# A change to a kernel

A Trainium2 kernel in raw Bass. Each change is traced through the code before it is run; then its result is given, and at the end why.

## The inputs

From the reference program:

~~~python
D_MODEL = 2048
BATCH = 1
SEQ = 512
DEPTH = 2
N_A_LAYERS = DEPTH // 2
N_B_LAYERS = DEPTH - N_A_LAYERS
S5_WIDTH = D_MODEL
S5_GROUP = 16
S5_GROUPS = S5_WIDTH // S5_GROUP
S5_STATE = 64
DT_MIN = 1e-3
DT_MAX = 1e-1
FOX_HEAD_DIM = 128
FOX_HEADS = D_MODEL // FOX_HEAD_DIM
FOX_WIDTH = FOX_HEADS * FOX_HEAD_DIM
Q_BLOCK = 128
RMS_EPS = 1e-6
NEG_INF = -1e30
F32 = jnp.float32
DEPTH_2 = 1
HEAD_DIM = 64
ATT_WIDTH = 1024
RWKV_WIDTH = 1024
MIX_WIDTH = ATT_WIDTH + RWKV_WIDTH
N_ATT_HEADS = ATT_WIDTH // HEAD_DIM
N_RWKV_HEADS = RWKV_WIDTH // HEAD_DIM
DIL_PATTERNS = ((128, 1), (512, 4), (2048, 16))
ATT_BLOCK = 128
ROPE_THETA = 10000.0
DECAY_LORA = 64
AAA_LORA = 64
GATE_LORA = 160
NORM_EPS = 1e-5
LNX_EPS = 64e-5
SHIFT_WIDTH = 3 * RWKV_WIDTH + DECAY_LORA + AAA_LORA + GATE_LORA
IN_WIDTH = 4 * ATT_WIDTH + SHIFT_WIDTH + RWKV_WIDTH
_first_inputs = second_inputs
_narrow_inputs = second_inputs
_drawn_inputs = setup_inputs
def setup_inputs(seed=0):
    out = dict(first_inputs(seed))
    for name, value in second_inputs(seed + 1).items():
        if name != "x":
            out[name + "_2"] = value
    return out
def setup_inputs(seed=0):
    import zlib
    import numpy as np
    out = dict(_drawn_inputs(seed))
    spreads = {}
    factors = {'s5_a_re': 8.0, 's5_b_glu': 5.726}
    for name, (base, spread) in spreads.items():
        noise = np.random.default_rng([zlib.crc32(name.encode()), seed]).standard_normal(out[name].shape)
        drawn = base * np.exp(spread * noise) if base else spread * noise
        out[name] = __import__('jax').numpy.asarray(drawn.astype(out[name].dtype))
    for name, factor in factors.items():
        out[name] = (out[name] * factor).astype(out[name].dtype)
    return out
~~~

## The kernel

This version passes the check below. Parts that the changes do not touch are left out, as marked.

~~~python
import math
from contextlib import ExitStack
import numpy as np
import concourse.bass as bass
from concourse import mybir
F32 = mybir.dt.float32
F32R = mybir.dt.float32r
I32 = mybir.dt.int32
ALU = mybir.AluOpType
ACT = mybir.ActivationFunctionType
AX = mybir.AxisListType
P = 128
T = 512
# ... lines 14 to 16 left out
L = 8
NCH = T // L
# ... lines 19 to 30 left out
N_B = 212
N_W2 = 216
N_TILES = 228
NBK = 7
# ... lines 35 to 49 left out
def program(nc, a):
    ctx = ExitStack()
    with ctx:
        def sb(name, shape, dt=F32):
# ... lines 54 to 62 left out
        g2 = sb("g2", [P, KT * T])
# ... lines 64 to 70 left out
        bank = ctx.enter_context(nc.psum_tensor("bank", [P, 8, 512], F32))
# ... lines 72 to 92 left out
        def k_range(n):
            if isinstance(n, int) and N_B <= n < N_W2:
                return range(0, NBK)
            if isinstance(n, int) and N_W2 <= n < N_W2 + 4:
                return range(NBK, KT)
# ... lines 98 to 106 left out
        def w_load(sp, n, slot, last=False):
            c = columns(n)
            late = last or isinstance(n, int) and n >= N_W2
            of = a["wall"][n + (N_B - N_W2) if late else n]
            sp.dma_start(wraw[:, slot, c], of[:, c]).then_inc(w_in[slot], 16)
        def w_load_next(sp, n, slot, last=False):
# ... lines 113 to 120 left out
        def make_lo(pool, n, slot, part=slice(None)):
            pool.wait_ge(w_hi, n + 1)
            for c in pieces(n)[part]:
                ins = pool.tensor_tensor(wlo[:, slot, c], wraw[:, slot, c], whi[:, slot, c].bitcast(F32), ALU.subtract)
            if part.stop is None:
# ... lines 126 to 156 left out
        m |= cut(g2, [("pr", SG * 9), ("pi", SG * 9), ("crq", SG), ("ciq", SG), ("r8", SG), ("m8", SG),
# ... lines 158 to 160 left out
        m |= cut(wk, [("ta", 1152), ("kst", 1024), ("ua", 512), ("ub", 512), ("ugb", 512), ("ph", 512),
                      ("t1", 512), ("t2", 512), ("hs", 512), ("yg", 512), ("kk", NCH)])
        PW = 3 * SP_
        pre = cut(g2[:, 2816:6272], [(f"v{i}", PW) for i in range(18)])
        et_all = wk[:, 4224:5248].rearrange("p (s r n) -> p s r n", s=L, r=2)
        par = g2[:, 6272:6272 + 3 * PW].rearrange("p (i n) -> p i n", i=3)
# ... lines 167 to 211 left out
        y_in = [sem(f"y_in{i}") for i in range(4)]
# ... lines 213 to 221 left out
        def col(base, k):
            if isinstance(k, int):
                return base[:, k * T:(k + 1) * T]
            return base[:, bass.ts(k, T)]
# ... lines 226 to 331 left out
        def turn(d, link, x, u, im, re):
            a_, b_ = slice(0, SP_), slice(SP_, P)
            t2, sn = halves(m["t2"]), halves(sinb[u])
            d.tensor_tensor(ps_t, x, halves(cosb[u]), ALU.mult)
            d.scalar_tensor_tensor(t2[a_], x[b_], re, sn[b_], ALU.mult, ALU.mult)
            link(d.scalar_tensor_tensor(t2[b_], x[a_], im, sn[a_], ALU.mult, ALU.mult))
        def dve_step(d, link, j, u, h, lo, hi):
# ... lines 339 to 342 left out
            if lo >= 2 and hi <= 17:
# ... lines 344 to 349 left out
                link(d.tensor_tensor(ps_t, ps_t, halves(m["t2"]), ALU.add))
# ... lines 351 to 355 left out
                d.tensor_tensor(halves(m["t1"]), ps_t, halves(m["t2"]), ALU.add).then_inc(hcs, 1)
# ... lines 357 to 400 left out
        def y_quarters(pe, phase, tt, q1_, ug_, hc):
            begun = set()
            for part in range(2):
                for g, half, i, q, r, rows, outs in quarters(phase):
                    at, of = i * NCH, g * NCH
                    start = phase == 0 and (half, q) not in begun
                    stop = phase == 1 and part == 1 and i == GT // 2 - 1
                    if part == 0 and (q >= r or phase == 0):
                        pe.matmul(ps_y[outs, half, at:at + NCH], tt[rows, g * P + q * SP_:g * P + (q + 1) * SP_],
                                  ug_[rows, of:of + NCH], start=start, stop=False)
                        begun.add((half, q))
                    if part == 1:
                        c = g * 144 + SC + q * SP_
                        ins = pe.matmul(ps_y[outs, half, at + 1:at + NCH], q1_[rows, c:c + SP_],
                                        hc[rows, of:of + NCH - 1], start=start, stop=stop)
                        begun.add((half, q))
            return ins
        def x_quarters(pe, phase, p_, ug_):
            for g, half, i, q, r, rows, outs in quarters(phase):
                ins = pe.matmul(ps_x[outs, half, i * NCH:(i + 1) * NCH], p_[rows, g * P + q * SP_:g * P + (q + 1) * SP_],
                                ug_[rows, g * NCH:(g + 1) * NCH], start=(phase == 0 and i == 0),
# ... lines 422 to 532 left out
        def steps(eng, step, link=None, per=0):
# ... lines 534 to 556 left out
        def in_bank(i, at=0, n=PW):
# ... lines 558 to 564 left out
        def power(d, link, outr, outi, inr, ini, mr, mi, t_, sign=ALU.subtract):
# ... lines 566 to 574 left out
        def state_powers(pool, link, ns):
            tmp = m["ta"][:, 0:256]
            for n in ns:
                mr, mi = (s_mr, s_mi) if n == 1 else s_sq[n // 4]
                to, of = slice(L - 2 * n, L - n), slice(L - n, L)
                power(pool, link, et_all[:, to, 0], et_all[:, to, 1], et_all[:, of, 0], et_all[:, of, 1],
# ... lines 581 to 585 left out
        def parameters(d, link):
# ... lines 587 to 621 left out
            for i, n in ((0, 1), (1, 1), (2, 2), (4, 4)):
                if i == 2:
                    z_scale(d, 2, 2, 0)
                of = slice(i + 1 - n, i + 1)
                to = slice(i + 1, i + 1 + n)
                power(d, link, pr3[:, :, to], pi3[:, :, to], pr3[:, :, of], pi3[:, :, of], bc(mr, 2, [P, SG, n]),
# ... lines 628 to 648 left out
        def split_hi(act, src, gain, base, square=None, after=None, landed=None, ks=range(KT), at=None):
            for k in ks:
                i = k if at is None else at(k)
                col = src[:, i * T:(i + 1) * T]
# ... lines 653 to 656 left out
                if gain is None:
                    act.activation(rhi[:, k, :], col, ACT.Copy).then_inc(r_hi, 1)
                else:
                    act.activation(rhi[:, k, :], col, ACT.Copy, scale=vec[:, gain + k:gain + k + 1]).then_inc(r_hi, 1)
                if square is not None:
                    sqb, sbase = square
                    wait(act, ssq, sbase + k - 1)
                    act.activation(sqb[k % 2], col, ACT.Square).then_inc(sq_f, 1)
        def split_lo(d, src, gain, base, square=None, ks=range(KT), at=None):
            for k in ks:
                i = k if at is None else at(k)
                col = src[:, i * T:(i + 1) * T]
                d.wait_ge(r_hi, base + k + 1)
                if gain is None:
                    d.tensor_tensor(rlo[:, k, :], col, rhi[:, k, :].bitcast(F32), ALU.subtract).then_inc(r_lo, 1)
                else:
                    d.scalar_tensor_tensor(rlo[:, k, :], col, vec[:, gain + k:gain + k + 1],
# ... lines 674 to 690 left out
        def norm_recip(d, link, which, out=None):
# ... lines 692 to 695 left out
        sg_f = [m["t1"], m["t2"]]
# ... lines 697 to 701 left out
        def vcol(base, k):
            return vec[:, base + k:base + k + 1] if isinstance(k, int) else vec[:, bass.ds(k + base, 1)]
        def tile_pairs(eng, n0, n1, body, link=None, per=0):
# ... lines 705 to 728 left out
        def y_load(sp, t):
            sp.dma_start(col(g1, y_at(t)).rearrange("c (s k) -> c s k", s=L), scr_y[t].rearrange("s c k -> c s k"))\
              .then_inc(y_in[t // 4], 16)
        def act_glu(act, n, u, h, j, more=True):
# ... lines 733 to 736 left out
            act.activation(sg_f[u], acc[u][:, :], ACT.Sigmoid, bias=vcol(V_BG, j)).then_inc(evac, 1)
        def dve_glu(d, link, n, u, h, j, y):
            d.wait_ge(evac, n + 3)
            link(d.tensor_tensor(sg_f[u], sg_f[u], col(g1, y), ALU.mult))
            d.tensor_tensor(col(g2, j), col(g2, j), sg_f[u], ALU.mult).then_inc(glu_m, 1)
        def act_out(act, n, u, h, j, gain, sbase, permuted, scaled=None):
            act_hi(act, n, u, h, scaled)
            act.wait_ge(gemm, n + 1)
            src, dst, sq = acc[u][:, :], col(g2, j), sqb[u]
# ... lines 746 to 751 left out
            act.activation(dst, src, ACT.Copy, scale=vcol(gain, j)).then_inc(evac, 1)
# ... lines 753 to 765 left out
        def residual_and_split(d, n, hbase, rgain, rbase):
            def scaled(k):
                d.tensor_tensor(banks[2 + k % 2], col(g2, k), banks[6], ALU.mult).then_inc(h_sc, 1)
            d.wait_ge(evac, n + 2)
            scaled(0)
            for k in range(KT):
                c = col(g1, k)
# ... lines 773 to 784 left out
        def split_rest(pool, rbase):
            pool.wait_ge(r_lo, rbase + K_DVE)
            for k in range(K_DVE, KT):
                pool.wait_ge(r_hi, rbase + k + 1)
                pool.tensor_tensor(rlo[:, k, :], col(g1, k), rhi[:, k, :].bitcast(F32), ALU.subtract).then_inc(r_lo, 1)
# ... lines 790 to 806 left out
        mf = cut(wk, [("kh", T), ("qh", T), ("vf", T), ("vt", T), ("zf", T), ("zs", T), ("nb", T), ("s", 1280),
# ... lines 808 to 910 left out
        def gate_out(d, h):
            d.wait_ge(f_o, h + 1)
            d.wait_ge(f_zs, h + 1)
            d.tensor_tensor(col(g2, h), banks[6][:, :], mf["zs"], ALU.mult).then_inc(f_g, 1)
# ... lines 915 to 920 left out
        def fox_silu(act, h):
            act.wait_ge(evac, 4 * h + (N_FOX + 6))
            wait(act, f_g, h)
            act.activation(mf["zs"], mf["zf"], ACT.Silu).then_inc(f_zs, 1)
# ... lines 925 to 1012 left out
        CH, NC_, NB = 64, T // 64, T // P
        LEV = 5
        w = cut(wk, [("mask2", P), ("lev", 7 * CH), ("blk", P), ("wa", T), ("sg0", T), ("sg1", T), ("lsl", 3 * P),
                     ("ex", 8), ("u", T + 2), ("r", T), ("k", T), ("v", T), ("zs", T), ("g", T)])
        w |= cut(g1, [("bonus", T), ("lw", T), ("a", T), ("lc", T), ("kk", T), ("t1", T), ("t2", T),
                      ("ar", 2 * T), ("bh", T), ("kh", T), ("bt", T), ("kt", T), ("vt", T), ("sh", T)])
        w["ys"], w["at"], w["rv"], w["wt"], w["uh"] = w["lw"], w["a"], w["kk"], w["t1"], w["t2"]
        HB = T // 2
        w |= cut(g2, [("ab0", T), ("ab1", T), ("ak0", T), ("ak1", T), ("xm0", HB), ("xm1", HB), ("xt0", HB),
                      ("xt1", HB), ("zm0", HB), ("zm1", HB), ("ml0", HB), ("ml1", HB)])
        ml = [w[f"ml{hd}"] for hd in range(2)]
        xm_all, xt_all, zm_all = g2[:, 4 * T:5 * T], g2[:, 5 * T:6 * T], g2[:, 6 * T:7 * T]
# ... lines 1025 to 1034 left out
        hs_ = [slice(0, CH), slice(CH, P)]
# ... lines 1036 to 1041 left out
        rw_zs = sem("rw_zs")
# ... lines 1043 to 1056 left out
        rw_tb = sem("rw_tb")
        rw_bc = sem("rw_bc")
        rw_bn = sem("rw_bn")
        rw_mm = sem("rw_mm")
        rw_mc = sem("rw_mc")
        rw_ml = sem("rw_ml")
        rw_zm = sem("rw_zm")
        rw_zc = sem("rw_zc")
        rw_xp = sem("rw_xp")
        rw_xc = sem("rw_xc")
        rw_xm = sem("rw_xm")
        rw_xf = sem("rw_xf")
        rw_pr, rw_pc = sem("rw_pr"), sem("rw_pc")
        rw_gm, rw_gr = sem("rw_gm"), sem("rw_gr")
        rw_sm, rw_sc = sem("rw_sm"), sem("rw_sc")
        rw_ym = sem("rw_ym")
        rw_yc = sem("rw_yc")
        rw_mu = sem("rw_mu")
        rw_cn = sem("rw_cn")
        rw_cs = sem("rw_cs")
        rw_vr = sem("rw_vr")
        rw_sd = sem("rw_sd")
        rw_out = sem("rw_out")
        def shift_mix(d, link, n, slot, mu, out, done, before):
            u = w["u"]
            wait(d, *before)
            d.wait_ge(gemm, n + 1)
            d.tensor_tensor(u[:, 1:T + 1], acc[slot][:, :], rstd[:, :], ALU.mult).then_inc(evac, 1)
            d.wait_ge(evac, n + 3)
            link(d.tensor_tensor(out, u[:, 0:T], u[:, 1:T + 1], ALU.subtract))
            d.scalar_tensor_tensor(out, out, mu, u[:, 1:T + 1], ALU.mult, ALU.add).then_inc(done, 1)
        scr_a = nc.dram_tensor("scr_a", [8, 5, P, T], F32).ap()
        scr_az = nc.dram_tensor("scr_az", [9, P, T], F32).ap()
        a_wr = sem("a_wr")
        a_zs = sem("a_zs")
# ... lines 1092 to 1098 stand in the diff
            elif i == 1:
                d.tensor_tensor(zt, acc[1][:, :], xt["rcos"], ALU.mult)
                ins = d.tensor_tensor(xt["zt2"], acc[1][:, :], xt["rsin"], ALU.mult)
            else:
                ins = d.tensor_tensor((zt, xt["zt3"])[i - 2], acc[i % 2][:, :], rstd[:, :], ALU.mult)
            ins.then_inc(evac, 1)
        def aside_store(sp, p, i):
# ... lines 1106 to 1112 stand in the diff
        xb_in, xb_out = [sem("xb_in0"), sem("xb_in1")], sem("xb_out")
        def xb_at(j):
            return (zt, xt["zt2"])[j % 2]
        def xb_load(sp, j):
            if j >= 2:
                sp.wait_ge(xb_out, 16 * j - 16)
            sp.dma_start(xb_at(j), scr_x[:, j * T:(j + 1) * T]).then_inc(xb_in[j % 2], 16)
        def xb_store(sp, j):
            sp.wait_ge(evac, N_B + j + 3)
            sp.dma_start(scr_x[:, j * T:(j + 1) * T], xb_at(j)).then_inc(xb_out, 16)
        def xb_add(d, j):
            d.wait_ge(gemm, N_B + j + 1)
            d.wait_ge(xb_in[j % 2], 16 * (j // 2) + 16)
            d.tensor_tensor(xb_at(j), xb_at(j), acc[j % 2][:, :], ALU.add).then_inc(evac, 1)
        def rw_inputs(d, link, p, i):
            n = 8 * p + (N_RWKV + i)
            mu = vec[:, V_MU + 3 * p + 3 + i:V_MU + 3 * p + 4 + i] if isinstance(p, int) else \
                vec[:, bass.ds(3 * p + (V_MU + 3 + i), 1)]
            shift_mix(d, link, n, i % 2, mu, w["rkv"[i]], rw_in, (rw_in, 3 * p + i))
        def rw_z(d, p):
            n = 8 * p + (N_RWKV + 3)
            d.wait_ge(gemm, n + 1)
            wait(d, rw_out, p)
            d.tensor_tensor(w["zs"], acc[1][:, :], rstd[:, :], ALU.mult).then_inc(evac, 1)
        def rw_silu(act, p):
            act.wait_ge(evac, 8 * p + (N_RWKV + 6))
            act.activation(w["zs"], w["zs"], ACT.Silu).then_inc(rw_zs, 1)
            act.activation(xt["zt3"], xt["zt3"], ACT.Silu).then_inc(a_zs, 1)
        def per_head(x):
            return x.rearrange("p (c t) -> p c t", c=NC_)
        def rw_dve(d, link, p, nxt):
            d.tensor_scalar(w["kk"], w["k"], vcol(V_KK, p), None, ALU.mult).then_inc(rw_kk, 1)
            d.wait_ge(rw_sg, p + 1)
            link(d.tensor_scalar(w["lw"], w["lw"], -math.exp(-0.5), None, ALU.mult))
# ... lines 1147 to 1152 left out
            d.tensor_tensor(w["t2"], w["t1"], w["lw"], ALU.subtract)
# ... lines 1154 to 1156 left out
            link(d.tensor_scalar(w["bonus"], w["bonus"], 1e-12, None, ALU.max))
            link(d.reciprocal(w["bonus"], w["bonus"]))
            link(d.tensor_tensor(w["kk"], w["kk"], w["bonus"], ALU.mult))
            d.wait_ge(rw_lc, p + 1)
            link(d.tensor_scalar(w["lc"], w["a"], 1.0, vcol(V_KA, p), ALU.subtract, ALU.mult))
            link(d.scalar_tensor_tensor(w["k"], w["lc"], 1.0, w["k"], ALU.add, ALU.mult))
            d.scalar_tensor_tensor(w["lc"], w["r"], vcol(V_RK, p), w["k"], ALU.mult, ALU.mult).then_inc(rw_rk, 1)
# ... lines 1164 to 1168 left out
            d.scalar_tensor_tensor(ar4[:, :, 0], blocks(w["kk"]), -1.0, blocks(w["t2"]), ALU.mult, ALU.mult)
# ... lines 1170 to 1173 left out
            d.tensor_tensor(w["bonus"], banks[6][:, :], w["v"], ALU.mult).then_inc(rw_bn, 1)
# ... lines 1175 to 1180 left out
            for hd in range(2):
                d.wait_ge(rw_mc, 4 * p + hd + 1)
                for e in range(2):
                    ins = d.tensor_tensor(half(block_of(xt_all, hd, e)[hs_[e], :]), ab4[hd][hs_[e], :, 0],
                                          bc(w["lev"][hs_[e], 0:CH], 1, [CH, NB, CH]), ALU.mult)
# ... lines 1186 to 1197 left out
                d.tensor_tensor(two_blocks, two_blocks, bank[:, 6:8, 0:HB], ALU.add).then_inc(rw_xc, 1)
                if l < LEV - 1:
                    d.wait_ge(rw_xc, 6 * p + l + 2)
                    d.transpose(xm_all, xt_all).then_inc(rw_xm, 1)
            aside(d, p, 2)
            def by_chunk(lo):
                return bank[:, 4:6, lo:lo + HB].rearrange("p e (b t) -> p b e t", b=NB)
            eye = bc(bc(w["lev"][:, 6 * CH:7 * CH], 1, [P, 2, CH]), 1, [P, NB, 2, CH])
            r4 = ar4[:, :, 1].rearrange("p b (e t) -> p b e t", e=2)
            d.wait_ge(rw_gm, 2 * p + 1)
            d.tensor_tensor(gi4, by_chunk(0), eye, ALU.add)
            d.tensor_tensor(r4, r4, by_chunk(HB), ALU.add).then_inc(rw_gr, 1)
            d.wait_ge(rw_gm, 2 * p + 2)
            new = bank[:, 6:8, 0:HB].rearrange("p e (b t) -> p b e t", b=NB)
            d.tensor_tensor(w["sh"][:, CH:7 * CH].rearrange("p (b e t) -> p b e t", b=3, e=2), new[:, 0:3],
                            bc(w["ex"][:, 0:6].rearrange("p (b e) -> p b e", b=3), 3, [P, 3, 2, CH]), ALU.mult)
            d.tensor_scalar(w["sh"][:, 7 * CH:8 * CH], new[:, 3, 0], w["ex"][:, 6:7], None, ALU.mult).then_inc(rw_sc, 1)
            d.wait_ge(rw_sc, 7 * p + 1)
            for c in range(1, NC_ - 1):
                nx = w["sh"][:, (c + 1) * CH:(c + 2) * CH]
                d.wait_ge(rw_sm, 6 * p + c)
                d.scalar_tensor_tensor(nx, banks[4][:, c * CH:(c + 1) * CH], w["ex"][:, c:c + 1], nx,
                                       ALU.mult, ALU.add).then_inc(rw_sc, 1)
                if not nxt and c == 3:
                    aside(d, p, 3)
                if not nxt and c >= 5:
                    xb_add(d, c - 5)
            if nxt:
                aside(d, p, 3)
            ys, cn = w["ys"], w["lc"]
            d.wait_ge(rw_mu, p + 1)
            d.scalar_tensor_tensor(cn, banks[6][:, :], -1 / CH, ys, ALU.mult, ALU.add).then_inc(rw_cn, 1)
            if not nxt:
                xb_add(d, 2)
# ... lines 1232 to 1253 stand in the diff
                steps_ += [(4 + i, k) for i in range(N_W2 - N_B) for k in range(NBK)]
            def fill(n):
                for i, k in [steps_.pop(0) for _ in range(min(n, len(steps_)))]:
                    project(pe, 8 * p + (N_MIX + i), i % 2, range(k, k + 1), wait_r=96 if not nxt and i >= 4 else None)
            pe.wait_ge(ls_in, 16 * p + 16)
            pe.wait_ge(lo_a, 3)
            pe.matmul(banks[2][:, :], w["lsl"][0:CH, 0:P], w["wa"][0:CH, :], start=True, stop=True)
            pe.matmul(banks[3][:, :], w["lsl"][CH:P, 0:P], w["wa"][CH:P, :], start=True, stop=True)
            pe.matmul(banks[4][:, :], w["lsl"][:, P:2 * P], w["sg0"], start=True, stop=False)
            pe.matmul(banks[4][:, :], w["lsl"][0:32, 2 * P:3 * P], w["sg1"][0:32, :], start=False, stop=True)\
              .then_inc(rw_lm, 1)
            fill(1)
            pe.wait_ge(evac, 8 * p + (N_RWKV + 6))
            pe.wait_ge(rw_in, 3 * p + 3)
            for b in range(NB):
                ins = pe.transpose(banks[7][:, b * P:(b + 1) * P], w["v"][:, b * P:(b + 1) * P], ident[:, :])
            ins.then_inc(rw_tv, 1)
            fill(5)
            pe.wait_ge(rw_sq, p + 1)
            pe.matmul(banks[5][:, :], w["blk"], w["bonus"], start=True, stop=True).then_inc(rw_n2, 1)
            fill(14)
            pe.wait_ge(rw_rk, p + 1)
            pe.matmul(banks[6][:, :], w["blk"], w["lc"], start=True, stop=True).then_inc(rw_bm, 1)
            fill(8)
            def registers(*values):
                for v in values:
                    pe.compute_val(v)
                pe.wait_ge(cst, 48)
            registers(p + 1)
            pe.wait_ge(rw_op, p + 1)
            pe.wait_ge(rw_vc, p + 1)
            for x, to in ((w["bh"], (2, 3)), (w["kh"], (4, 7))):
                for b in range(NB):
                    for e, hd in ((0, 0), (1, 1), (0, 1), (1, 0)):
                        ins = pe.matmul(banks[to[hd]][hs_[e], b * P:(b + 1) * P],
                                        x[hs_[hd], b * P + e * CH:b * P + (e + 1) * CH],
                                        ar4[hs_[hd], b, :, e * CH:(e + 1) * CH], start=True, stop=True)
                ins.then_inc(rw_mm, 1)
            def transposes(to, of):
                for b in range(NB):
                    ins = pe.transpose(banks[to][:, b * P:(b + 1) * P], of(b), ident[:, :])
# ... lines 1295 to 1297 left out
            pe.wait_ge(rw_bn, p + 1)
# ... lines 1299 to 1302 left out
            def level_z():
                for b in range(NB):
                    bs = slice(b * CH, (b + 1) * CH)
                    for hd, e in ((0, 0), (0, 1), (1, 0), (1, 1)):
                        ins = pe.matmul(banks[2 + e][hs_[e ^ hd], bs], ml[hd][hs_[e], bs],
                                        block_of(xm_all, hd, e)[hs_[e], bs], start=True, stop=True)
                return ins
            def level_x():
                for b in range(NB):
                    bs = slice(b * CH, (b + 1) * CH)
                    for hd, e in ((0, 0), (0, 1), (1, 1), (1, 0)):
                        row = e ^ hd
                        z = zm_all[hs_[row], e * HB + b * CH:e * HB + (b + 1) * CH]
                        x = xflip[hs_[row], bs] if hd else block_of(xt_all, 0, e)[hs_[e], bs]
                        ins = pe.matmul(banks[6 + row][hs_[e], bs], z, x, start=True, stop=True)
# ... lines 1318 to 1320 left out
            for l in range(LEV):
# ... lines 1322 to 1325 left out
                if l == 0:
# ... lines 1327 to 1329 left out
                    for b in range(NB):
                        for hd in range(2):
                            for e in range(2):
                                vs = values(b, e, hd)
                                ins = pe.matmul(banks[5][hs_[e], vs], ak4[hd][hs_[e], b, 0], w["vt"][hs_[e], vs],
# ... lines 1335 to 1345 left out
            for b in range(NB):
                for hd in range(2):
                    for e in range(2):
                        vs = values(b, e, hd)
                        ins = pe.matmul(banks[6][hs_[e], vs], block_of(xt_all, hd, e)[hs_[e], b * CH:(b + 1) * CH],
                                        w["rv"][hs_[e], vs], start=True, stop=True)
            ins.then_inc(rw_pr, 1)
            for b in range(NB):
                for hd in range(2):
                    for e in range(2):
                        vs = values(b, e, hd)
                        ins = pe.matmul(banks[7][hs_[e], vs], block_of(xt_all, hd, e)[hs_[e], b * CH:(b + 1) * CH],
                                        w["at"][hs_[e], vs], start=True, stop=True)
# ... lines 1359 to 1361 left out
            for b, e, hd in quads:
                pe.matmul(banks[2 + e][hs_[hd], b * CH:(b + 1) * CH], w["vt"][hs_[e], values(b, e, hd)],
                          ak4[hd][hs_[e], b, 1], start=(b == 0), stop=False)
            registers(3 * p + 3)
            pe.wait_ge(rw_pc, 3 * p + 3)
            for b, e, hd in quads:
                pe.matmul(banks[4 + e][hs_[hd], b * CH:(b + 1) * CH], w["wt"][hs_[e], values(b, e, hd)],
                          w["bt"][hs_[e], values(b, e, hd)], start=True, stop=True)
            for b, e, hd in quads:
                ins = pe.matmul(banks[4 + e][hs_[hd], HB + b * CH:HB + (b + 1) * CH], w["wt"][hs_[e], values(b, e, hd)],
                                ab4[hd][hs_[e], b, 1], start=True, stop=True)
            ins.then_inc(rw_gm, 1)
            fill(3)
            for b, e, hd in quads:
                c = 2 * b + e
                if c < NC_ - 1:
                    pe.matmul(banks[6 + e][hs_[hd], b * CH:(b + 1) * CH], w["kt"][hs_[e], values(b, e, hd)],
                              w["vt"][hs_[e], values(b, e, hd)], start=(b == 0), stop=False)
            for b, e, hd in quads:
                c = 2 * b + e
                if c < NC_ - 1:
                    pe.matmul(banks[6 + e][hs_[hd], b * CH:(b + 1) * CH], w["bt"][hs_[e], values(b, e, hd)],
                              w["uh"][hs_[e], values(b, e, hd)], start=False, stop=(c >= NC_ - 3))
            for b, e, hd in quads:
                ins = pe.matmul(banks[2 + e][hs_[hd], b * CH:(b + 1) * CH], w["uh"][hs_[e], values(b, e, hd)],
                                ab4[hd][hs_[e], b, 1], start=False, stop=False)
# ... lines 1388 to 1392 left out
            for c in range(1, NC_):
                b, e, cs = c // 2, c % 2, slice(c * CH, (c + 1) * CH)
                state = [w["sh"][hs_[hd], cs] for hd in range(2)]
                registers(7 * p + c)
                pe.wait_ge(rw_sc, 7 * p + c)
                if c < NC_ - 1:
                    for hd in range(2):
                        ins = pe.matmul(banks[4][hs_[hd], cs], gi4[hs_[hd], b, e], state[hd], start=True, stop=True)
                    ins.then_inc(rw_sm, 1)
                for hd in range(2):
                    ins = pe.matmul(banks[2 + e][hs_[hd], b * CH:(b + 1) * CH], state[hd],
                                    ar4[hs_[hd], b, 1, e * CH:(e + 1) * CH], start=False, stop=(c >= NC_ - 2))
# ... lines 1405 to 1415 left out
        def w2_of(k):
            return col(g2, k + 8) if k < 8 else at_out(k - 8)
        def w2_hi(act, ks):
            for k in ks:
                if k >= 7:
                    act.wait_ge(*((rw_out, 8) if k == 7 else (a_g, k - 7)))
                act.activation(rhi[:, k, :], w2_of(k), ACT.Copy).then_inc(r_hi, 1)
        def w2_lo(eng, ks):
            for k in ks:
                eng.wait_ge(r_hi, 96 + k + 1)
                eng.tensor_tensor(rlo[:, k, :], w2_of(k), rhi[:, k, :].bitcast(F32), ALU.subtract).then_inc(r_lo, 1)
        def rw_act(act, p, nxt):
# ... lines 1428 to 1434 left out
            act.activation(w["lw"], banks[2][:, :], ACT.Sigmoid, bias=vcol(V_W0, p))
            act.activation(w["a"], banks[3][:, :], ACT.Sigmoid, bias=vcol(V_A0, p)).then_inc(rw_sg, 1)
            act.activation(w["g"], banks[4][:, :], ACT.Copy).then_inc(rw_gc, 1)
            act.wait_ge(rw_kk, p + 1)
            act.activation(w["bonus"], w["kk"], ACT.Square).then_inc(rw_sq, 1)
# ... lines 1440 to 1443 left out
            act.activation(w["bonus"], banks[5][:, :], ACT.Sqrt).then_inc(rw_nr, 1)
# ... lines 1445 to 1447 left out
            act.activation(w["t2"], w["t2"], ACT.Exp)
# ... lines 1449 to 1458 left out
            for l in range(LEV):
                act.wait_ge(rw_xc, 6 * p + l + 1)
                act.activation(xflip[hs_[0], :], block_of(xt_all, 1, 1)[hs_[1], :], ACT.Copy)
                act.activation(xflip[hs_[1], :], block_of(xt_all, 1, 0)[hs_[0], :], ACT.Copy).then_inc(rw_xf, 1)
# ... lines 1463 to 1475 left out
            if not nxt:
                act.wait_ge(gemm, N_B)
                w2_hi(act, range(0, 3))
                make_hi(act, N_B + 1, 1, (N_B + 1) // 2)
                w2_hi(act, range(3, NBK))
# ... lines 1481 to 1487 left out
            if not nxt:
                act.wait_ge(evac, N_B + 2)
                act.activation(xt["zt3"], xt["zt3"], ACT.Silu).then_inc(a_zs, 1)
# ... lines 1491 to 1494 left out
            act.activation(w["t2"], banks[7][:, :], ACT.Sqrt, bias=vec[:, V_EPSL:V_EPSL + 1], scale=1 / CH)\
# ... lines 1496 to 1498 left out
        def rw_pool(pool, p, nxt):
            n1 = 8 * p + N_MIX
            def lo(i, part=slice(None)):
                if nxt or i < 4:
                    make_lo(pool, n1 + i + 1, (i + 1) % 2, part)
# ... lines 1504 to 1514 left out
                if i in (1, 3, 5):
                    lo(2, {1: slice(0, 1), 3: slice(1, 3), 5: slice(3, None)}[i])
            for i in range(3, 8):
                lo(i)
        def rw_sp(sp, p, nxt):
            for i in range(8 if nxt else 4):
                if i == 0 and nxt:
                    sp.wait_ge(rw_lm, p + 1)
                w_load_next(sp, 8 * p + (N_MIX + 2 + i), i % 2)
                if i == 0 and nxt:
                    sp.dma_start(w["lsl"], a["lrank"][p + 1]).then_inc(ls_in, 16)
                if 1 <= i <= 3:
                    aside_store(sp, p, i - 1)
                if i == 4:
                    aside_z(sp, p)
            if not nxt:
                aside_z(sp, p)
        at = cut(g1[:, 3584:], [("s0", 1280), ("s1", 1280), ("p0", 1280), ("vt1", T)])
        at |= {"p1": wk[:, 6560:6560 + 1280], "vt0": w["a"], "zs0": w["t1"], "zs1": w["bonus"],
               "in0": wk[:, 704:704 + 3 * T], "sw0": wk[:, 3146:3146 + 2 * T],
               "in1": g2[:, 0:3 * T], "sw1": g2[:, 3 * T:5 * T]}
        p2 = [w["u"][:, 0:T], wk[:, 5706:5706 + 768]]
        def at_out(p):
            return (w["lw"], w["lc"], w["kk"], w["t2"], w["v"])[p] if p < 5 else col(g2, p)
        at_q, at_k, at_v = ([at[f"in{u}"][:, i * T:(i + 1) * T] for u in range(2)] for i in range(3))
        a_ld = [sem("a_ld0"), sem("a_ld1")]
        a_lz = [sem("a_lz0"), sem("a_lz1")]
        a_qk = sem("a_qk")
        a_vt, a_vc = sem("a_vt"), sem("a_vc")
        a_s = sem("a_s")
        a_mx = sem("a_mx")
        a_e = sem("a_e")
        a_p = sem("a_p")
        a_pt = sem("a_pt")
        a_pa, a_pd = sem("a_pa"), sem("a_pd")
# ... lines 1550 to 1556 stand in the diff
            o = 16 * hd + 4 * i
            return xt["st"][:, o + b0:o + b1]
        def at_load(sp, p):
            u = p % 2
            if p >= 2:
                sp.wait_ge(a_s, 8 * (p - 1))
# ... lines 1563 to 1585 stand in the diff
            for b in (3, 2, 1, 0):
                bank, o = as_at[b]
# ... lines 1588 to 1595 stand in the diff
            if h >= 2:
                d.wait_ge(a_pt, 3 * h - 3)
# ... lines 1598 to 1604 stand in the diff
        def at_exp(act, h, bs):
            hd = h % 2
            for b in bs:
                sc = at[f"s{hd}"][:, tri[b]:tri[b] + (b + 1) * P]
                act.wait_ge(a_mx, 4 * h + 4 - b)
                act.activation(sc, sc, ACT.Exp, scale=-1.0,
                               bias=stat(hd, 0, b, b + 1), accum_out=stat(hd, 1, b, b + 1)).then_inc(a_e, 1)
        def at_divide(d, link, h):
            hd = h % 2
            for b in (2, 0):
                d.wait_ge(a_e, 4 * h + 4 - b)
                link(d.reciprocal(stat(hd, 2, b, b + 2), stat(hd, 1, b, b + 2)))
                for c in (b + 1, b):
                    sc = at[f"s{hd}"][:, tri[c]:tri[c] + (c + 1) * P]
                    d.tensor_scalar(sc, sc, stat(hd, 2, c, c + 1), None, ALU.mult).then_inc(a_p, 1)
        def at_transpose(pe, h):
            hd = h % 2
            for n, kbs in ((2, (2,)), (3, (3, 1)), (4, (0,))):
                pe.wait_ge(a_p, 4 * h + n)
                for kb in kbs:
                    bank, o = ap_at[kb]
                    for qb in range(kb, 4):
                        ins = pe.transpose(ab_[hd][bank][:, o + (qb - kb) * P:o + (qb - kb + 1) * P],
                                           at[f"s{hd}"][:, tri[qb] + kb * P:tri[qb] + (kb + 1) * P], ident[:, :])
                ins.then_inc(a_pt, 1)
        def at_part(h, kb):
            bank, o = ap_at[kb]
            return at_p(h, kb), ab_[h % 2][bank][:, o:o + (4 - kb) * P]
        def at_p(h, kb):
            n = (4 - kb) * P
            if h % 3 == 2:
                return p2[0] if kb == 0 else p2[1][:, p_tri[kb] - T:p_tri[kb] - T + n]
            return at[f"p{h % 3}"][:, p_tri[kb]:p_tri[kb] + n]
        def at_copy_dve(d, h):
# ... lines 1639 to 1648 left out
        def at_values(pe, p):
# ... lines 1650 to 1653 left out
            for kb in range(4):
                for hd in range(2):
                    ins = pe.matmul(banks[1][hs_[hd], kb * P:T],
# ... lines 1657 to 1666 left out
            act.wait_ge(a_vt, p + 1)
            if p >= 2:
                act.wait_ge(a_o, p - 1)
            act.activation(at[f"vt{p % 2}"], banks[0][:, :], ACT.Copy).then_inc(a_vc, 1)
        def at_gate(d, p):
            d.wait_ge(a_o, p + 1)
            d.wait_ge(a_lz[p % 2], 16 * (p // 2) + 16)
            d.tensor_tensor(at_out(p), banks[1][:, :], at[f"zs{p % 2}"], ALU.mult).then_inc(a_g, 1)
        def at_pe(pe):
            for h in range(LAST + 1):
                at_scores(pe, h)
                if h:
                    at_transpose(pe, h - 1)
                if h % 2 == 0:
                    at_turn_v(pe, h // 2)
                if h == 0:
                    project(pe, N_B + 3, 1, range(2, NBK), wait_r=96)
                if h % 2 and h >= 3:
                    at_values(pe, (h - 3) // 2)
            pe.wait_ge(a_vc, 8)
            project(pe, N_W2, 0, range(7, 9), wait_r=96)
            at_transpose(pe, LAST)
            project(pe, N_W2, 0, range(9, 11), wait_r=96)
            at_values(pe, 7)
            project(pe, N_W2, 0, range(11, KT), wait_r=96)
        def at_dve(d, link):
            for h in range(LAST + 1):
                if h % 2 == 0 and h >= 4:
                    at_gate(d, h // 2 - 2)
                at_minima(d, h)
                if h:
                    at_copy_dve(d, h - 1)
                if h == 1:
                    d.wait_ge(xb_out, 64)
# ... lines 1701 to 1709 stand in the diff
            w2_lo(d, range(14, 15))
            at_gate(d, 7)
            w2_lo(d, range(15, KT))
        def at_act(act):
            for h in range(LAST + 1):
                at_exp(act, h, (3, 2))
                if h:
                    at_copy_act(act, h - 1)
# ... lines 1718 to 1730 stand in the diff
            w2_lo(pool, range(0, NBK))
            make_lo(pool, N_B + 1, 1)
            make_lo(pool, N_B + 2, 0)
            make_lo(pool, N_B + 3, 1)
            for p in range(8):
# ... lines 1736 to 1746 stand in the diff
            w_load_next(sp, N_B + 3, 1)
            xb_store(sp, 0)
            sp.wait_ge(rw_op, 8)
            at_load(sp, 0)
# ... lines 1751 to 1756 stand in the diff
            at_load_z(sp, 0)
# ... lines 1758 to 1770 stand in the diff
            sp.wait_ge(r_lo, 108)
            sp.wait_ge(a_g, 8)
            sp.wait_ge(xb_out, 64)
            for k, n, done in ((0, 2, x_in), (2, 6, f_x), (6, 11, f_x), (11, 16, f_x)):
                sp.dma_start(g1[:, k * T:n * T], scr_x[:, k * T:n * T]).then_inc(done, 16)
        f_x = sem("f_x")
        f_r = sem("f_r")
        f_out = sem("f_out")
        def dve_last(d, link, n, u, j, sbase, first=False):
            d.wait_ge(gemm, n + 1)
            d.tensor_tensor(col(g1, j), col(g1, j), acc[u][:, :], ALU.add).then_inc(evac, 1)
            d.wait_ge(sq_f, j + 49)
            wait(d, ssq, sbase + j)
            if first:
                d.tensor_copy(ssum[:, :], sqb[u]).then_inc(ssq, 1)
            else:
                d.tensor_tensor(ssum[:, :], ssum[:, :], sqb[u], ALU.add).then_inc(ssq, 1)
        def act_last(act, n, u, h, j, more=True):
            if more:
                act_hi(act, n, u, h)
            act.wait_ge(evac, n + 3)
            wait(act, ssq, 79 + j)
            act.activation(sqb[u], col(g1, j), ACT.Square).then_inc(sq_f, 1)
        block = ctx.enter_context(nc.Block())
        sqb0 = [banks[5], banks[6]]
        @block.sync
        def _(sp):
            sp.dma_start(vec[:, :], a["vec"]).then_inc(cst, 16)
            sp.dma_start(par, a["par"]).then_inc(par_in, 16)
            sp.dma_start(ident[:, :], a["ident"]).then_inc(cst, 16)
            sp.dma_start(wk[:, 6272:6336], a["kn"]).then_inc(cst, 16)
            for i in range(4):
                k = 4 * i
                sp.dma_start(g1[:, k * T:(k + 4) * T], a["xp"][:, k * T:(k + 4) * T]).then_inc(x_part[i], 16)
# ... lines 1805 to 1824 left out
            for k in range(0, 14, 7):
                sp.dma_start(g2[:, k * T:(k + 7) * T].rearrange("p (k t) -> p k t", k=7),
# ... lines 1827 to 1845 left out
            for name, of in (("rcos", "cos"), ("rsin", "sin"), ("bias", "abias")):
                sp.dma_start(xt[name], a[of]).then_inc(p6_in, 16)
# ... lines 1848 to 1902 left out
        def _(act):
# ... lines 1904 to 1920 left out
            for k in range(KT):
# ... lines 1922 to 1925 left out
                split_hi(act, g1, None, 0, landed=(y_in, 64), ks=range(k, k + 1), at=y_at)
            make_hi(act, 33, 1, 16)
            z_silu(act, 30, col(g2, 14))
            z_silu(act, 31, col(g2, 15))
# ... lines 1930 to 1935 left out
            split_hi(act, g2, None, 0, after=(glu_m, 0), ks=range(0, 4))
            act_glu(act, 47, 1, 23, 15, more=False)
            split_hi(act, g2, None, 0, after=(glu_m, 0), ks=range(4, KT))
# ... lines 1939 to 1955 left out
            split_hi(act, g2, None, 0, after=(f_g, 0), ks=range(0, 6))
            fox_exp(act, KT - 1)
            split_hi(act, g2, None, 0, after=(f_g, 0), ks=range(6, 10))
            fox_pt(act, KT - 1)
            fox_silu(act, KT - 1)
            split_hi(act, g2, None, 0, after=(f_g, 0), ks=range(10, KT))
# ... lines 1962 to 1969 left out
            for i in range(3):
# ... lines 1971 to 1976 left out
                elif i == 1:
# ... lines 1978 to 1996 left out
        def _(d):
            link = Chain(d, vch)
            d.sem_inc(evac, 2)
            d.sem_inc(a_wr, 16)
# ... lines 2001 to 2019 left out
            split_lo(d, g2, None, 32, ks=range(0, 4))
            dve_glu(d, link, 47, 1, 23, 15, 11)
            split_lo(d, g2, None, 32, ks=range(4, KT))
# ... lines 2023 to 2036 left out
            split_lo(d, g2, None, 64, ks=range(0, 6))
            softmax_divide(d, link, KT - 1)
            split_lo(d, g2, None, 64, ks=range(6, 10))
            gate_out(d, KT - 1)
            split_lo(d, g2, None, 64, ks=range(10, KT))
# ... lines 2042 to 2054 left out
            d.memset(xt["zt3"], 0.0)
            for name in ("rcos", "rsin"):
                ins = d.tensor_tensor(xt[name], xt[name], rstd[:, :], ALU.mult)
# ... lines 2058 to 2117 left out
(V_G1, V_SGN, V_HPI, V_EPS6, V_EPS5, V_RND, V_RNM, V_ONE, V_BF, V_BG, V_GPOST0, V_GKV, V_GPRE, V_GPOST1, V_G2, V_GF,
 V_MU, V_W0, V_A0, V_KK, V_KA, V_RK, V_LG, V_LB, V_EPSL, NVEC) = np.cumsum(
# ... lines 2120 to 2131 left out
def lay_out(i):
    po, to = channel_order(), token_order()
    out = {}
    x = np.asarray(i["x"])[0]
    out["xp"] = x.T.reshape(KT, P, T)[:, :, to].transpose(1, 0, 2).reshape(P, KT * T)
# ... lines 2137 to 2140 left out
    both = np.stack([u[0::2], z[4:12], u[1::2]], axis=1).reshape(24, P, D)
# ... lines 2142 to 2170 left out
    for at, name in ((V_W0, "w0_2"), (V_A0, "a0_2"), (V_KK, "k_k_2"), (V_KA, "k_a_2"), (V_RK, "r_k_2"),
                     (V_LG, "lnx_g_2"), (V_LB, "lnx_b_2")):
# ... lines 2173 to 2242 left out
~~~

## The check

Each version is built for the chip and then run in the instruction-level simulator with its race detector on. The run must end, and the outputs must be finite and agree with the reference within bounds. A version can fail by a data race, a semaphore race, a deadlock, NaN or inf, wrong values, a read of memory that it has not written, or a refusal by the build. The simulator fills memory that was never written with NaN and refuses most reads of bytes that still belong to an earlier tile. The race detector takes semaphore waits and drains, with what follows from them, as order. Queue order serves between TensorE's matmuls and transposes, except in the row-tile case below; on another engine it does not order a compute instruction's write after an earlier compute instruction's read, whatever the distance. It also counts as data races, when nothing orders them, two engines on one PSUM bank and 32-partition quadrant, reads included; two matmuls from different row tiles of one tiling mode into one bank and quadrant; and two Pool instructions in which different Q7 cores both read or both write the same 16 partitions, the cores being counted from each operand's start partition. A wait on an engine's compute instruction covers its earlier compute instructions. Most reads of SBUF or PSUM bytes last written under another tensor's name are refused, padding included.

## Change 1, to the kernel above

~~~diff
--- before.py
+++ after.py
@@ -1092,7 +1092,7 @@
         xt = cut(wk[:, 6560:], [("rcos", T), ("rsin", T), ("zt2", T), ("zt3", T), ("bias", 1280), ("st", 32)])
         def aside(d, p, i):
             d.wait_ge(gemm, 8 * p + (N_MIX + i + 1))
-            d.wait_ge(a_wr, 96 * p + (16, 48, 80, 112)[i])
+            d.wait_ge(a_wr, 192 * p + (16, 96, 176, 208)[i])
             if i == 0:
                 d.scalar_tensor_tensor(zt, acc[0][:, :], -CH ** -0.5, xt["rcos"], ALU.mult, ALU.mult)
                 ins = d.scalar_tensor_tensor(xt["zt2"], acc[0][:, :], -CH ** -0.5, xt["rsin"], ALU.mult, ALU.mult)
@@ -1106,7 +1106,9 @@
             sp.wait_ge(evac, 8 * p + (N_MIX + i + 3))
             sp.dma_start(scr_a[p, i], zt).then_inc(a_wr, 16)
             if i < 2:
-                sp.dma_start(scr_a[p, 3 + i], xt["zt2"]).then_inc(a_wr, 16)
+                for q in range(4):
+                    to, of = 32 * q, 32 * (q ^ 1)
+                    sp.dma_start(scr_a[p, 3 + i, to:to + 32], xt["zt2"][of:of + 32, :]).then_inc(a_wr, 16)
         def aside_z(sp, p):
             sp.wait_ge(a_zs, p + 1)
             sp.dma_start(scr_az[p], xt["zt3"]).then_inc(a_wr, 16)
@@ -1232,22 +1234,26 @@
                 return
             rw_inputs(d, link, p + 1, 0)
             rw_root(d, link, p)
-            rw_norm(d, link, p)
+            for part in range(3):
+                rw_norm(d, link, p, part)
             rw_inputs(d, link, p + 1, 1)
             rw_inputs(d, link, p + 1, 2)
             rw_z(d, p + 1)
         def rw_root(d, link, p):
             d.wait_ge(rw_sd, p + 1)
             link(d.reciprocal(w["t2"], w["t2"]))
-        def rw_norm(d, link, p):
+        def rw_norm(d, link, p, part):
             cn = w["lc"]
-            link(d.tensor_tensor(cn, cn, w["t2"], ALU.mult))
-            link(d.tensor_scalar(cn, cn, vcol(V_LG, p), vcol(V_LB, p), ALU.mult, ALU.add))
-            d.wait_ge(rw_bn, p + 1)
-            link(d.tensor_tensor(cn, cn, w["bonus"], ALU.add))
-            link(d.tensor_tensor(cn, cn, w["g"], ALU.mult))
-            d.wait_ge(rw_zs, p + 1)
-            d.tensor_tensor(col(g2, p + 8), cn, w["zs"], ALU.mult).then_inc(rw_out, 1)
+            if part == 0:
+                link(d.tensor_tensor(cn, cn, w["t2"], ALU.mult))
+                link(d.tensor_scalar(cn, cn, vcol(V_LG, p), vcol(V_LB, p), ALU.mult, ALU.add))
+            elif part == 1:
+                d.wait_ge(rw_bn, p + 1)
+                link(d.tensor_tensor(cn, cn, w["bonus"], ALU.add))
+                link(d.tensor_tensor(cn, cn, w["g"], ALU.mult))
+            else:
+                d.wait_ge(rw_zs, p + 1)
+                d.tensor_tensor(col(g2, p + 8), cn, w["zs"], ALU.mult).then_inc(rw_out, 1)
         def rw_pe(pe, p, nxt):
             steps_ = [(i, k) for i in range(8 if nxt else 4) for k in range(KT)]
             if not nxt:
@@ -1550,7 +1556,7 @@
         a_o = sem("a_o")
         a_g = sem("a_g")
         ab_ = [[banks[2], banks[3], banks[4]], [banks[5], banks[6], banks[7]]]
-        as_at = [(1, 384), (1, 0), (2, 0), (0, 0)]
+        as_at = [(2, 384), (1, 0), (2, 0), (0, 0)]
         ap_at = [(1, 0), (2, 0), (0, 0), (2, 384)]
         LAST = 15
         def stat(hd, i, b0, b1):
@@ -1563,23 +1569,28 @@
                 sp.wait_ge(a_vt, p - 1)
             sp.dma_start(at[f"in{u}"].rearrange("p (i t) -> p i t", i=3), scr_a[p, 0:3].rearrange("i p t -> p i t"))\
               .then_inc(a_ld[u], 16)
-            for i in range(4):
-                to, of = 32 * i, 32 * (i ^ 1)
-                sp.dma_start(at[f"sw{u}"][to:to + 32, :].rearrange("p (i t) -> p i t", i=2),
-                             scr_a[p, 3:5, of:of + 32].rearrange("i p t -> p i t")).then_inc(a_ld[u], 16)
+            sp.dma_start(at[f"sw{u}"].rearrange("p (i t) -> p i t", i=2), scr_a[p, 3:5].rearrange("i p t -> p i t"))\
+              .then_inc(a_ld[u], 16)
+        a_du = [y_in[2], y_in[3]]
+        def at_double(sp, p):
+            u = p % 2
+            sp.wait_ge(a_qk, p + 1)
+            for hd in range(2):
+                sp.dma_start(at[f"sw{u}"][hs_[hd], :], at[f"in{u}"][hs_[1 - hd], 0:2 * T]).then_inc(a_du[u], 16)
         def at_load_z(sp, p):
             if p >= 2:
                 sp.wait_ge(a_g, p - 1)
             sp.dma_start(at[f"zs{p % 2}"], scr_az[p + 1]).then_inc(a_lz[p % 2], 16)
         def at_turn(pool, p):
             u = p % 2
-            pool.wait_ge(a_ld[u], 80 * (p // 2) + 80)
+            pool.wait_ge(a_ld[u], 32 * (p // 2) + 32)
             qk = at[f"in{u}"][:, 0:2 * T]
             pool.tensor_tensor(qk, qk, at[f"sw{u}"], ALU.add).then_inc(a_qk, 1)
         def at_scores(pe, h):
             p, hd, u = h // 2, h % 2, h // 2 % 2
             if hd == 0:
                 pe.wait_ge(a_qk, p + 1)
+                pe.wait_ge(a_du[u], 32 * (p // 2) + 96)
             if h == 1:
                 pe.wait_ge(rw_cn, 8)
                 pe.wait_ge(rw_sd, 8)
@@ -1588,8 +1599,12 @@
                 n = (b + 1) * P
                 if h >= 2 and b:
                     pe.wait_ge(*((a_pd, h - 1), (a_pa, 3 * h - 3), (a_pa, 3 * h - 5))[b - 1])
+                if b == 0:
+                    pe.wait_ge(a_s, 4 * h + 2)
                 to = ab_[hd][bank][:, o:o + n]
-                pe.matmul(to, at_q[u][hs_[hd], b * P:(b + 1) * P], at_k[u][hs_[hd], 0:n], start=True, stop=True)\
+                q_, k_, rows = (at_q[u], at_k[u], hs_[hd]) if b in (0, 3) else \
+                    (at[f"sw{u}"][:, 0:T], at[f"sw{u}"][:, T:2 * T], hs_[1 - hd])
+                pe.matmul(to, q_[rows, b * P:(b + 1) * P], k_[rows, 0:n], start=True, stop=True)\
                   .then_inc(a_s, 1)
         def at_minima(d, h):
             hd = h % 2
@@ -1598,7 +1613,7 @@
             for b in (3, 2, 1, 0):
                 bank, o = as_at[b]
                 n = (b + 1) * P
-                d.wait_ge(a_s, 4 * h + (4 - b if b >= 2 else 4))
+                d.wait_ge(a_s, 4 * h + (2 if b >= 2 else 4))
                 d.tensor_tensor_reduce(at[f"s{hd}"][:, tri[b]:tri[b] + n], ab_[hd][bank][:, o:o + n],
                                        xt["bias"][:, tri[b]:tri[b] + n], 1.0, 3.0e38, ALU.add, ALU.min,
                                        stat(hd, 0, b, b + 1)).then_inc(a_mx, 1)
@@ -1701,9 +1716,10 @@
                 at_divide(d, link, h)
                 if h == 0:
                     xb_add(d, 3)
+                if h == 2:
                     rw_root(d, link, 7)
-                if h == 1:
-                    rw_norm(d, link, 7)
+                if 3 <= h <= 5:
+                    rw_norm(d, link, 7, h - 3)
             at_gate(d, 6)
             at_copy_dve(d, LAST)
             d.wait_ge(r_lo, 110)
@@ -1718,13 +1734,11 @@
                 at_exp(act, h, (1, 0))
                 if h % 2 == 0:
                     at_copy_v(act, h // 2)
-                if h == 3:
-                    w2_hi(act, range(NBK, 8))
                 if 1 <= h <= 2:
                     act.wait_ge(gemm, N_W2 + h - 2)
                     make_hi(act, N_W2 + h - 1, h - 1, (N_W2 + h - 1) // 2)
-                if h % 2 and h >= 5:
-                    w2_hi(act, range((h - 5) // 2 + 8, (h - 5) // 2 + 9))
+                if h % 2 and h >= 7:
+                    w2_hi(act, {7: range(7, 9), 9: range(9, 11), 11: range(11, 12), 13: range(12, 13), 15: range(13, 14)}[h])
             at_copy_act(act, LAST)
             w2_hi(act, range(14, KT))
         def at_pool(pool):
@@ -1736,11 +1750,11 @@
                 at_turn(pool, p)
                 if 1 <= p <= 2:
                     make_lo(pool, N_W2 + p - 1, p - 1)
-                if p >= 2:
-                    w2_lo(pool, range(p + 5, p + 6))
+                if p >= 4:
+                    w2_lo(pool, (range(7, 9), range(9, 10), range(10, 12), range(12, 13))[p - 4])
             w2_lo(pool, range(13, 14))
         def at_sp(sp):
-            sp.wait_ge(a_wr, 16 + 96 * 8)
+            sp.wait_ge(a_wr, 16 + 192 * 8)
             xb_load(sp, 0)
             xb_load(sp, 1)
             w_load_next(sp, N_B + 2, 0)
@@ -1751,6 +1765,7 @@
             xb_load(sp, 2)
             sp.wait_ge(rw_ym, 8)
             at_load(sp, 1)
+            at_double(sp, 0)
             xb_store(sp, 1)
             xb_load(sp, 3)
             aside_z(sp, 8)
@@ -1758,13 +1773,16 @@
             for i in range(2):
                 xb_store(sp, 2 + i)
                 w_load_next(sp, N_W2 + i, i)
-            sp.wait_ge(a_wr, 16 + 96 * 8 + 16)
-            at_load(sp, 2)
-            sp.wait_ge(rw_out, 8)
-            at_load_z(sp, 1)
-            for p in range(3, 8):
+            sp.wait_ge(a_wr, 16 + 192 * 8 + 16)
+            at_double(sp, 1)
+            for p in range(2, 8):
                 at_load(sp, p)
-                at_load_z(sp, p - 1)
+                if p == 3:
+                    sp.wait_ge(rw_out, 8)
+                    at_load_z(sp, 1)
+                if p >= 3:
+                    at_load_z(sp, p - 1)
+                at_double(sp, p)
             at_load_z(sp, 7)
             for n in (N_W2 + 2, N_W2 + 3):
                 w_load_next(sp, n, n % 2)
~~~

### Trace

1. The diff, hunk by hunk.
 - `aside` and its stores: `a_wr` thresholds; the `zt2` store becomes four 32-row stores into `scr_a`.
 - `rw_norm` splits into three parts: DVE, `w["lc"]`, `g2`.
 - `as_at`: score block b=0 moves from bank entry 1 to entry 2.
 - `at_load`: `sw{u}` in one DMA. New `at_double` reuses `y_in[2]` and `y_in[3]` as `a_du`. `at_turn` threshold changes.
 - `at_scores`: wait on `a_du`, a wait at b=0, and rows from `sw{u}` for b in (1, 2).
 - `at_minima`: threshold on `a_s`.
 - `at_dve`, `at_act`, `at_pool`: `rw_root`, `rw_norm`, `w2_hi` and `w2_lo` move to other heads.
 - `at_sp`: new totals of `a_wr`, calls of `at_double`, order of loads.

2. `a_wr`. Per p there are stores of 80 (i=0: one `zt` plus four), 80 (i=1), 16 (i=2) and 16 (`aside_z`), which is 192. From the initial 16: before i=0 of p=0 the value is 16, before i=1 it is 96, before i=2 it is 176. For i=3, `zt3` must be free of `aside_z(p)`, so 16+80+80+16+16 = 208. All four match `(16, 96, 176, 208)`. At each wait only those DMAs have been issued, because each store waits for the `evac` of the next `aside`. The final waits, 16+192*8 and 16 more, agree. Closed.

3. Is the half swap still the same? The old load put `scr_a` rows `of` into `sw` rows `to`, with `of` = 32*(i^1). The new store puts `zt2` rows 32*(q^1) into `scr_a` rows 32*q, and the load is straight. The q blocks cover all 128 rows. Values agree.

4. `a_ld[u]`: two DMAs, 32 per load. p=0 waits 32, p=2 waits 64, p=7 waits 32*3+32 = 128 after four loads on u=1. Closed.

5. `a_du`. `y_load` increments `y_in[t // 4]` by 16 for four t, so `y_in[2]` and `y_in[3]` stand at 64, which is what `landed=(y_in, 64)` waits for. Two DMAs of `at_double` give 32: p=0 makes 96, p=2 makes 128, and the wait is `32 * (p // 2) + 96`. The next doubling on the same u follows `at_load(p+2)`, which waits `a_s` at 8*(p+1), and PE reached that only after its own `a_du` wait. Closed.

6. `at_double` against Pool and PE. It waits `a_qk` at p+1, so Pool has read `sw{u}` and written `qk` before the DMA overwrites `sw{u}`. It copies `in` rows of head hd to `sw` rows of the other half, 2*T columns, q then k. PE takes `sw[:, 0:T]` and `sw[:, T:2*T]` at `hs_[1 - hd]`, which hold head hd: `sw[hs_[1-hd]]` comes from `in[hs_[hd]]`. Values agree. `at_load(p+2)` overwrites `sw` after all eight scores of p. Closed.

7. PSUM placement of scores. The loop is `for b in (3, 2, 1, 0)`, so within head h the increments of `a_s` are b=3 at 4h+1, b=2 at 4h+2, b=1 at 4h+3, b=0 at 4h+4. New placement for hd=0: b=3 in `banks[2]`, b=1 in `banks[3]`, b=2 in `banks[4]` columns 0 to 383, b=0 in `banks[4]` columns 384 to 511. The WAR against copies of head h-2 for entry 2 is taken by the b=2 wait `(a_pa, 3*h-3)`, earlier on PE. The copies themselves are left out, but that value is three Act increments for every head up to h-2.

8. Row tiles. b=3 and b=0 read `hs_[hd]`; b=2 and b=1 read `hs_[1 - hd]`. b=2 and b=0 now share a bank from different row tiles. `pe.wait_ge(a_s, 4 * h + 2)` at b=0 holds it until b=3 and b=2 are done, so the two writes are ordered. b=3 and b=1 sit alone in their banks.

9. Does DVE read `banks[4]` while PE writes b=0 there? `at_minima` walks b=3, 2, 1, 0 with `d.wait_ge(a_s, 4 * h + (2 if b >= 2 else 4))`. For h=0, the b=2 `tensor_tensor_reduce` starts after `a_s` reaches 2 and reads `banks[4]` columns 0 to 383. PE's b=0 matmul also needs only `a_s` at 2, then writes `banks[4]` columns 384 to 511. Its M is 128, so both touch all four quadrants.

10. Could something else order that pair? PE's b=0 would have to wait for DVE's `a_mx` of b=2, and no such wait is there: its waits are `a_s` and, for b≥1 of later heads, `a_pd` or `a_pa` of earlier heads. DVE would have to wait `a_s` at 4h+4 before b=2; it waits 4h+2. The `a_pt` wait at 3h-3 speaks of an earlier head. DVE reads b=3 first, which spends time, but time is no order. In the code before, b=0 shared entry 1 with b=1, and both readers waited 4h+4, while b=2 had its bank alone. The Trainium skill's page on PSUM says that a TensorE write and a VectorE read on one bank and quadrant collide even at disjoint columns. So the pair is unordered, for every head 0 to 15.

11. `rw_norm` timing. `rw_root` at h=2, parts at h=3, 4, 5, so `rw_out` reaches 8 at h=5. `at_gate(1)`, which writes `w["lc"]`, comes at h=6, and `zs1` in `w["bonus"]` is loaded after `rw_out` 8. `in0` (704 to 2239) and `sw0` (3146 to 4169) do not cover `w["g"]` at 5194. Closed.

12. Deadlock in the new orders? SP at p=3 waits `rw_out` 8 (DVE h=5) before `at_double(3)`, needed by PE at h=6. `at_load_z(p-1)` needs `a_g` p-2, from the gate at h=2p-2, before h=2p. Pool after `at_turn(4)` waits for k=8, made by Act at h=7; `at_turn(5)` is needed at h=10. After `at_turn(5)`, k=9 comes at Act h=9; after `at_turn(6)`, k=11 at Act h=11 with `a_g` 4 from DVE h=10, and `at_turn(7)` is needed at h=14. No cycle appears.

13. Weighing. Counts, the doubled operands, row tiles and the new queue orders close. The pair of step 9 stays open on every head: DVE's read of score block b=2 and PE's write of block b=0 in the same bank, ordered by nothing. It is met at the first head, ahead of any output comparison. The forecast is a data race, a PSUM bank conflict.

Verdict before the run: it fails with a data race (chance of passing: 6 in 100).

### Result

The version failed with a data race.

~~~text
PsumBankConflict: PSUM bank conflict (core 0): PE WRITE(bank) and the earlier DVE READ(bank) both use PSUM bank 4, partitions 0-31, and nothing orders them: the earlier instruction is DVE instruction #1780 and engine PE is only synchronized with DVE instructions through #1776.
Prior Instruction I-5597 : DVE TENSOR_TENSOR_REDUCE_ADD_MIN wait:S[a_s]>=2 out=[dt.float32@g1_set+3968:[[8192, 128], [1, 384]], dt.float32@wk_set+9890:[[9920, 128], [1, 1]]] in=[dt.float32@bank_set+2048:[[4096, 128], [1, 384]], dt.float32@wk_set+8992:[[9920, 128], [1, 384]], 300000000000000000000000000000000000000, 1] isa_opcode=174 verify=True op_name=TENSOR_TENSOR_REDUCE_ADD_MIN rd1_en=True subdim=0 shape=CustomDveShape.TTSS imm2=0.0 row=1 perf_max=0 stateful=False 
Current Instruction I-11623 :  PE Matmult wait:S[a_s]>=2 out=[dt.float32@bank_set+2432:[[4096, 128], [1, 128]]] in=[dt.float32@wk_set+1216:[[9920, 64], [1, 128]], dt.float32@wk_set+704:[[9920, 64], [1, 128]]] start_tensor_calc=True stop_tensor_calc=True tile_size=(64, 128) tile_position=(0, 0)  update:S[a_s]++1
~~~

## Trying a fix

Steps 9 and 10 found it: DVE instruction #1780, waiting `S[a_s]>=2`, reads b=2's 384 columns at `bank_set+2048`, while PE writes b=0 at `bank_set+2432`. Both lie in PSUM bank 4. The repair must place that read after b=0, in every head.

~~~diff
--- before.py
+++ after.py
@@ -1614,5 +1614,5 @@
                 bank, o = as_at[b]
                 n = (b + 1) * P
-                d.wait_ge(a_s, 4 * h + (2 if b >= 2 else 4))
+                d.wait_ge(a_s, 4 * h + (2 if b == 3 else 4))
                 d.tensor_tensor_reduce(at[f"s{hd}"][:, tri[b]:tri[b] + n], ab_[hd][bank][:, o:o + n],
                                        xt["bias"][:, tri[b]:tri[b] + n], 1.0, 3.0e38, ALU.add, ALU.min,
~~~

DVE still reads b=3 at count 2, in a bank that no other score block of the head uses. Its read of b=2 now follows all four matmuls, so b=0 is complete in the shared bank. PE's wait before b=0 needs only earlier PE increments, so no cycle arises, and no count or space changes. The remaining risk is a second fault in the new row tiles, loads or left-out copies that the first one hid. Chance of passing: 84 in 100.

The patched version passed the check.

The run confirms that the new edge removes the conflict and that no second fault shows in the simulator; the patched version was not run on a chip. The patch cures the fault. It gives up the overlap of DVE's read of b=2 with PE's b=1 and b=0 matmuls. The try says that the repair must place the read after b=0; that is too strong, since taking b=0 out of that bank removes the pair as well. That place to mend is `as_at`: b=0 back at `(1, 384)`, its PE wait raised to `4 * h + 3`; no run tested that.

## Why change 1 failed

The deciding rule is in the check and on the Trainium skill's PSUM page: a TensorE write and a VectorE read on one bank and quadrant collide even at disjoint columns. That page reports `PSUM_COLLISION` and wrong data in colliding reads when they overlap in time, so a chip is exposed too (not run). Before the change, b=0 shared a bank with b=1, and both reads waited for 4h+4.

The trace in hindsight. The forecast was right, and by the real cause: the finding of steps 9 and 10 holds, and it decides the case. Step 10's list of PE waits is incomplete: `at_scores` also waits for `a_qk` and `a_du` at even heads and for `rw_cn` and `rw_sd` at h=1. None of these follows DVE's read of b=2 in the same head, so the pair stays unordered. Step 2's reason is inexact: `aside_store` waits for the `evac` of the aside that it stores, and `aside_z` waits for `a_zs`. Its totals stand.

Recounted: `a_wr` 80+80+16+16 = 192 with waits 16, 96, 176, 208; `a_du` 64+32 = 96 at p=0; `a_ld` 32 for p=0 and 128 for p=7.

Step 7 rested on left-out lines, the copies that increment `a_pa`, as it said. Step 12's search for a cycle also leans on left-out lines of `at_copy_act` and `at_values`.

The patched version leaves the stores, `at_double`, row tiles and `rw_norm` order unchanged, so its pass settles those doubts for the simulator.

To carry over. When a block of matmul output moves into a PSUM bank that another block uses, check each access by another engine to the quadrants that the new write touches: either its wait must cover the new write's completion, or the new write must wait for its completion. Two waits that are both met before either access ends order nothing, and disjoint columns do not help.
